# A change to a kernel

A Trainium2 kernel in Tile. Each change is traced through the code before it is run; then its result is given, and at the end why.

## The inputs

From the reference program:

~~~python
D_MODEL = 1024
BATCH = 1
SEQ = 256
DEPTH = 2
N_A = DEPTH // 2
N_B = DEPTH - N_A
N_DENSE = (DEPTH + 1) // 2
N_MOE = DEPTH // 2
GLA_HEADS = 4
GLA_DK = D_MODEL // 2 // GLA_HEADS
GLA_DV = D_MODEL // GLA_HEADS
GLA_QK = GLA_HEADS * GLA_DK
GLA_V = GLA_HEADS * GLA_DV
GLA_GATE_RANK = 16
GLA_GATE_NORM = 16.0
GLA_CHUNK = 64
GLA_IN = 2 * GLA_QK + GLA_V + GLA_GATE_RANK + GLA_V
SB_HEADS = 8
SB_HEAD_DIM = D_MODEL // SB_HEADS
SB_BLOCK = 128
FFN_DIM = 2816
N_EXPERTS = 8
TOP_K = 2
EXPERT_DIM = 3584
RMS_EPS = 1e-6
HEAD_DIM = 64
A_HEADS = 16
A_WIDTH = A_HEADS * HEAD_DIM
DILATED_PAIRS = ((128, 1), (512, 4), (2048, 16))
B_HEADS = D_MODEL // (2 * HEAD_DIM)
B_QK_WIDTH = 2 * B_HEADS * HEAD_DIM
B_V_DIM = 2 * HEAD_DIM
B_WIDTH = B_HEADS * B_V_DIM
IN_WIDTHS = (A_WIDTH, A_WIDTH, A_WIDTH, A_WIDTH,
             B_QK_WIDTH, B_QK_WIDTH, B_WIDTH, B_WIDTH,
             D_MODEL, D_MODEL)
IN_TOTAL = sum(IN_WIDTHS)
ROPE_THETA = 500000.0
ROPE_DIM = HEAD_DIM // 4
def setup_inputs(seed=0):
    out = dict(first_inputs(seed))
    for name, value in second_inputs(seed + 1).items():
        if name != "x":
            out[name + "_2"] = value
    return out
def setup_inputs(seed=0):
    import zlib
    import numpy as np
    out = dict(_drawn_inputs(seed))
    spreads = {}
    factors = {'norm_w_2': 3.996, 'lambda_k1_2': 3.127, 'subln_w_2': 8.0}
    for name, (base, spread) in spreads.items():
        noise = np.random.default_rng([zlib.crc32(name.encode()), seed]).standard_normal(out[name].shape)
        drawn = base * np.exp(spread * noise) if base else spread * noise
        out[name] = jnp.asarray(drawn.astype(out[name].dtype))
    for name, factor in factors.items():
        out[name] = (out[name] * factor).astype(out[name].dtype)
    return out
~~~

## The kernel

This version passes the check below. Parts that the changes do not touch are left out, as marked.

~~~python
import math
from contextlib import ExitStack
import numpy as np
import concourse.bass as bass
import concourse.tile as tile
from concourse import mybir
F32 = mybir.dt.float32
F32R = mybir.dt.float32r
I32 = mybir.dt.int32
AF = mybir.ActivationFunctionType
ALU = mybir.AluOpType
AX = mybir.AxisListType
P = 128
D = 1024
KT = D // P
S = 256
# ... lines 17 to 23 stand in the diff
NEG = -1e30
LOWEST = -3.0e38
def shape_constants():
    r = np.arange(P)
    a, b = r[:, None], r[None, :]
    same = (a // 64) == (b // 64)
    cols = {}
# ... lines 31 to 36 stand in the diff
    cols["gla_mask"] = np.where(a <= b, 1.0, 0.0)
    cols["sb_tri"] = np.where(a > b, -1.0, 0.0)
    cols["sb_mask"] = np.where(a < b, 1.0, 0.0)
    def rows(fn):
        out = np.zeros((P, 384))
# ... lines 42 to 44 left out
    def dil(d):
# ... lines 46 to 50 left out
    cols["causal"] = rows(lambda d: np.where(d >= 0, 0.0, NEG))
    inv = (1.0 / (np.float32(500000.0) ** (np.arange(0, 16, 2, dtype=np.float32) / np.float32(16)))).astype(np.float32)
    ang = np.arange(S, dtype=np.float32)[:, None] * inv[None, :]
    cos, sin = np.cos(ang), np.sin(ang)
    cc = np.concatenate([cos, cos], 1).reshape(2, P, 16).transpose(1, 0, 2).reshape(P, 32)
    ss = np.concatenate([-sin, sin], 1).reshape(2, P, 16).transpose(1, 0, 2).reshape(P, 32)
    cols["cos"], cols["sin"] = cc, ss
    at, parts, x = {}, [], 0
    for n, v in cols.items():
        at[n] = (x, x + v.shape[1])
        x += v.shape[1]
# ... lines 62 to 68 stand in the diff
LA = 3
RAW = 4
MORE = 6
NFIRST = 3
DELAYS = {"gla": ((1, 3), (1, 3)), "ffn": ((1, 3), (1, 3)), "sb": ((3, 3), (1, 3)), "moe": ((1, 3), (2, 3)),
# ... lines 74 to 79 left out
def whole(ctx, tc, T, out, tap):
    nc = tc.nc
    mm = nc.tensor.matmul
    V, A = nc.vector, nc.scalar
    act = A.activation
    cpool = ctx.enter_context(tc.tile_pool(name="consts", bufs=1))
    ring = ctx.enter_context(tc.tile_pool(name="ring", bufs=1))
    psum = ctx.enter_context(tc.tile_pool(name="psum", bufs=1, space=bass.MemoryType.PSUM))
    ctx.enter_context(tc.manual_schedule())
    ALL = slice(None)
    counter = [0]
    def nm(s):
        counter[0] += 1
        return f"{s}_{counter[0]}"
    def flat(t):
        return t.rearrange("p a b -> p (a b)")
    rings, ring_at, held = {}, {}, {}
    def deal(**kw):
        rings.clear()
        ring_at.clear()
        for k, v in kw.items():
            rings[k] = v
            ring_at[k] = 0
    def bank(which):
        r = rings[which]
        until(lambda: any(b not in held for b in r))
        return take_bank(which)
    def grab(which):
        while all(b in held for b in rings[which]):
            yield
        return take_bank(which)
    def take_bank(which):
        r = rings[which]
        while r[ring_at[which] % len(r)] in held:
            ring_at[which] += 1
        b = r[ring_at[which] % len(r)]
        ring_at[which] += 1
        held[b] = psum.tile([P, 512], F32, tag=f"b{b}", name=nm(f"ps{which}"), bufs=1)
        return held[b]
    def drop(*pss):
        for ps in pss:
            b = [b for b in held if held[b] is ps]
            assert len(b) == 1
            del held[b[0]]
    now = [0]
    procs = []
    def spawn(gen, delay=1):
        procs.append([now[0] + delay, gen])
# ... lines 128 to 133 left out
    def tick():
        now[0] += 1
        for p in list(procs):
            if p[0] <= now[0]:
                try:
                    p[0] = now[0] + (next(p[1]) or 1)
                except StopIteration:
                    procs.remove(p)
    def until(cond):
        for _ in range(10000):
            if cond():
                return
            tick()
        raise RuntimeError("never ready")
# ... lines 148 to 150 left out
    X = cpool.tile([P, 2, D], F32, name="X")
    gains = cpool.tile([P, len(GAINS), KT], F32, name="gains_sb")
    consts = {}
    def load_consts(pool, i, parts=None):
        names = CONST_GROUPS[i]
        c0, c1 = CONST_AT[names[0]][0], CONST_AT[names[-1]][1]
        t = pool.tile([P, c1 - c0], F32, name=f"consts{i}")
        for n in names:
            a, b = CONST_AT[n]
            consts[n] = t[:, a - c0:b - c0]
        cuts = [c0] + (parts or []) + [c1]
        return [(t[:, a - c0:b - c0], T["consts"][:, a:b]) for a, b in zip(cuts, cuts[1:])]
# ... lines 163 to 165 left out
    for half in range(2):
        for tt in range(2):
            hs = slice(half * 512, (half + 1) * 512)
            nc.sync.dma_start(X[:, tt, hs], T["x"][0, tt * P:(tt + 1) * P, hs])
    def C(n):
        return consts[n]
    ident = C("ident")
    ones = cpool.tile([P, P], F32, name="ones")
    nc.gpsimd.memset(ones, 1.0)
    def bc_rows(ap2d, n):
# ... lines 176 to 184 stand in the diff
        add(f"gla_k{j}", w, 0, 8, 512 + j * 256, 256)
        add(f"gla_q{j}", w, 0, 8, j * 256, 256)
    for n, c0 in (("v", 1024), ("r", 2064)):
        for j in range(2):
            for c in range(2):
# ... lines 190 to 198 left out
    add("ffn_d10", T["ffn_w_down"][0], 2560, 2, 0, D)
    for j in range(4):
        for n in "kqv" if j else "kvq":
            add(f"sb_{n}{j}", T["sb_w_q"][0] if n == "q" else T["sb_w_kv"], 0, 8, j * 256 + (D if n == "v" else 0), 256, n != "v")
# ... lines 203 to 219 stand in the diff
    for l in range(2):
        for ns in [SEGS[:NFIRST]] + [[n] for n in SEGS[NFIRST:]]:
            for c in range(2):
                for n in ns:
                    add(f"h{l}_{n}_{c}", T["w_in_2"][l], c * 512, 4, SEG_AT[n[:2]] * D + int(n[2]) * 512, 512)
        for n, ww in (("pa", "w_proj_a_2"), ("pb", "w_proj_b_2")):
            for j in range(2):
                for c in range(2):
                    add(f"h{l}_{n}{j}_{c}", T[ww][l], c * 512, 4, j * 512, 512)
        for c in range(2):
            for j in range(2):
                add(f"h{l}_o{j}_{c}", T["w_out_2"][l], c * 512, 4, j * 512, 512)
# ... lines 232 to 239 stand in the diff
            i = st["dma"]
            src, a, b, _ = plan[order[i]]
            pool_, tag, until_i = slot = free.pop(0)
            if i >= until_i:
# ... lines 244 to 266 stand in the diff
        i = st["hi"]
        his[i] = part_tile("whi", i, LA + 2)
        A.copy(his[i], part_of(i))
        st["hi"] += 1
    def lo_next():
        i = st["lo"]
        los[i] = part_tile("wlo", i, LA + 1)
# ... lines 274 to 292 stand in the diff
        st["pos"] += 1
        return his.pop(i), los.pop(i)
    def mm3(o, a, b, start, stop):
        mm(o, a[0], b[0], start=start, stop=False)
        mm(o, a[0], b[1], start=False, stop=False)
        mm(o, a[1], b[0], start=False, stop=stop)
    def sl(pair, *idx):
        return (pair[0][idx], pair[1][idx])
    def toks(tt):
        return slice(tt * P, (tt + 1) * P)
    def cols(j):
        return slice(j * 512, (j + 1) * 512)
# ... lines 305 to 311 left out
        V.tensor_scalar(t.bitcast(I32), v.bitcast(I32), 1, None, op0=ALU.logical_shift_right)
# ... lines 313 to 323 left out
    def pair_tile(pool, tag, bufs=1):
        return (pool.tile([P, KT, S], F32R, tag=tag + "h", name=nm(tag + "h"), bufs=bufs),
                pool.tile([P, KT, S], F32R, tag=tag + "l", name=nm(tag + "l"), bufs=bufs))
    def turn_half(j, src, dsts, which, gcols, dones, gap=1):
        while sum(b not in held for b in rings[which]) < 2:
            yield
        kps = (2 * j, 2 * j + 1)
        pss = [take_bank(which) for _ in kps]
        for kp, ps in zip(kps, pss):
# ... lines 333 to 337 left out
        for i, ((hi, lo), g) in enumerate(zip(dsts, gcols)):
            while i and len(dones[0]) < 2:
                yield
            for kp, ps in zip(kps, pss):
                ks = (kp * 2, kp * 2 + 1)
# ... lines 343 to 353 left out
    class Norm:
        def __init__(self, pool, dsts, which, gcols, delays, R=False):
# ... lines 356 to 360 left out
            self.rstd = pool.tile([P, 2], F32, tag="rs_y", name=nm("ry"))
            self.ready = False
            self.R = pool.tile([P, S], F32, tag="rfree", name=nm("rfree")) if R else None
        def start(self, j):
            turn, squares = self.delays[j]
# ... lines 366 to 393 left out
    def gain(i):
        return gains[:, i, :]
    def proj_T(name, xT, which):
        pb = bank(which)
        ps = pb.rearrange("p (c t) -> p c t", c=2)
        for c in range(2):
            wt = part(name, c)
# ... lines 401 to 405 left out
    def proj_T_first(names, xTs, which, norm):
        until(lambda: 0 in norm.done)
        pump(st["pos"])
        ws = [part(n, c, ahead=False) for n in names for c in range(2)]
        pss = [bank(which) for _ in ws]
# ... lines 411 to 417 left out
    def proj(segs, xT, which, norm=None, wait=False):
# ... lines 419 to 422 left out
        pss = {}
# ... lines 424 to 441 left out
    def out_proj(prefix, xT, done, which, nxt, rows=None):
        pss = {}
# ... lines 444 to 469 left out
    t_at = [0]
    def T_pair():
        t_at[0] += 1
        return pair_tile(cpool, f"T{t_at[0] % 2}")
    deal(w=[0, 1, 2, 3], m=[4, 5], a=[6, 7], t=[6, 7], n=[4, 5, 6, 7])
    load_more()
    with tc.tile_pool(name="gla", bufs=1) as pool:
# ... lines 477 to 483 left out
        at = pool.tile([P, 4, 2, P], F32, name="at")
# ... lines 485 to 487 left out
        xT = T_pair()
        norm = Norm(cpool, [xT], "n", [gain(G_ATT0)], DELAYS["gla"], R=True)
# ... lines 490 to 499 left out
        for io in [base_consts[1]] + load_consts(pool, 1):
# ... lines 501 to 514 left out
        had = set()
# ... lines 516 to 609 left out
            state = pool.tile([P, 2, 256], F32, tag="st", name=nm("st"), bufs=2)
# ... lines 611 to 655 left out
        rstd = norm.rstd
        for j in range(2):
            def gated(j, tt, ps):
                sg = pool.tile([P, 512], F32, tag="sg", name=nm("sg"), bufs=4)
# ... lines 660 to 670 left out
        xT = T_pair()
        norm = Norm(cpool, [xT], "n", [gain(G_FFN0)], DELAYS["ffn"], R=True)
# ... lines 673 to 678 left out
    more = ctx.enter_context(ExitStack())
    more_pool = more.enter_context(tc.tile_pool(name="more", bufs=1))
    free.extend((more_pool, f"more{i}", past_moe) for i in range(MORE))
    load_more()
    deal(f=[0, 1, 2, 3], d=[0, 1, 2, 3], w=[4, 5, 6, 7], t=[6, 7], n=[4, 5, 6, 7])
    with tc.tile_pool(name="ffn", bufs=1) as pool:
# ... lines 685 to 703 left out
                 pool.tile([P, 2, S], F32R, tag="hl", name=nm("hl"), bufs=2))
# ... lines 705 to 714 left out
        def down(j):
            until(lambda: j in hs_)
            h = hs_.pop(j)
            ws = {}
            steps = [(kk, half) for kk in range(2) for half in range(2)]
            if j == 10:
                ws = {kk: part(f"ffn_d{j}", kk) for kk in range(2)}
                steps = [(kk, half) for half in range(2) for kk in range(2)]
            for kk, half in steps:
                if kk not in ws:
                    ws[kk] = part(f"ffn_d{j}", kk)
                for tt in range(2):
                    if (tt, half) not in acc:
                        acc[tt, half] = bank("d")
                    mm3(acc[tt, half], sl(h, ALL, kk, toks(tt)), sl(ws[kk], ALL, 0, cols(half)), j == 0 and kk == 0, j == 10 and kk == 1)
                if j == 10 and kk == 1:
                    def add_in(half=half):
                        for tt in range(2):
                            V.scalar_tensor_tensor(X[:, tt, cols(half)], acc[tt, half], norm.rstd[:, tt:tt + 1], X[:, tt, cols(half)], ALU.mult, ALU.add)
                            drop(acc[tt, half])
                        nxt.start(half)
                    after(1, add_in)
                tick()
        first = proj_T_first(["ffn_g0", "ffn_u0"], [xT, xT], "f", norm)
# ... lines 739 to 746 left out
        nxt = Norm(cpool, [kvT, aT], "n", [gain(G_KV), gain(G_ATT1)], DELAYS["sb"], R=True)
        down(10)
        norm = nxt
    if tap("ffn", X):
        return
    deal(f=[0, 1, 2, 3], w=[0, 1, 2, 3], z=[4, 5], s=[6], o=[7], t=[6, 7], n=[4, 5, 6, 7])
    with tc.tile_pool(name="sb", bufs=1) as pool:
        for io in load_consts(pool, 2):
# ... lines 755 to 759 left out
        rstd = norm.rstd
# ... lines 761 to 764 left out
            V.tensor_mul(diag(t), diag(t), C("sb_mask").unsqueeze(1).to_broadcast([P, 2, P]))
        def stick(h, q, k, v):
# ... lines 767 to 790 left out
            wt = pool.tile([P, 384], F32, tag="wt", name=nm("wt"), bufs=3)
# ... lines 792 to 856 left out
                valued.add(j)
            after(1, ev)
        xT = T_pair()
        norm = Norm(cpool, [xT], "n", [gain(G_FFN1)], DELAYS["moe"])
# ... lines 861 to 867 stand in the diff
        sel = pool.tile([P, 2, NE], F32, name="sel")
        pos = pool.tile([P, 2, NE], F32, name="pos")
# ... lines 870 to 877 stand in the diff
                for i in range(2):
                    e = 2 * pr + i
                    V.tensor_scalar(pick[:, tt, i, :], C("iota"), pos[:, tt, e:e + 1], sel[:, tt, e:e + 1], op0=ALU.is_equal, op1=ALU.mult)
        def route():
            lp = yield from grab("y")
            for k in range(KT):
                while k // 4 not in norm.done:
                    yield
# ... lines 886 to 892 stand in the diff
            yield
# ... lines 894 to 900 stand in the diff
                V.tensor_tensor(eq[:, tt], other[tt], mine[tt], ALU.is_equal)
            for tt in range(2):
                V.tensor_tensor(gt[:, tt], other[tt], mine[tt], ALU.is_gt)
            V.tensor_mul(eq, eq, C("low").rearrange("p (a b) -> p a b", a=NE).unsqueeze(1).to_broadcast([P, 2, NE, NE]))
# ... lines 905 to 916 left out
            for tt in range(2):
                V.tensor_scalar(lg[:, tt, :], lg[:, tt, :], rstd[:, tt:tt + 1], None, op0=ALU.mult)
            for j in range(2):
                for tt in range(2):
                    act(xs[0][:, tt, cols(j)], X[:, tt, cols(j)], AF.Copy, scale=rstd[:, tt:tt + 1])
# ... lines 922 to 928 stand in the diff
                    V.scalar_tensor_tensor(xs[1][:, tt, cols(j)], X[:, tt, cols(j)], rstd[:, tt:tt + 1], xs[0][:, tt, cols(j)], ALU.mult, ALU.subtract)
                if j == 0:
                    top = pool.tile([P, 2], F32, name="top")
                    V.tensor_reduce(top, lg, AX.X, ALU.max)
# ... lines 933 to 939 left out
            yield 2
            V.tensor_mul(gates_, gates_, sel)
            gsum = pool.tile([P, 2], F32, name="gsum")
            V.tensor_reduce(gsum, gates_, AX.X, ALU.add)
# ... lines 944 to 966 stand in the diff
                if last:
                    evac(*last)
# ... lines 969 to 1112 stand in the diff
                return ps
            def raw_weights(shape):
# ... lines 1115 to 1121 stand in the diff
            x2, y = xy[:, 0, :].rearrange("p (k t) -> p k t", k=KT), xy[:, 1, :]
            for k in range(KT):
                ps = bank("t")
                for i in range(4):
# ... lines 1126 to 1132 stand in the diff
                    for c in range(2):
                        wf = raw_weights([P, 4, 512])
                        nc.sync.dma_start(wf, chunk(T[ww][0, e], c * 512, 4, g * 512, 512))
# ... lines 1136 to 1148 stand in the diff
                    nc.sync.dma_start(wf, chunk(T["moe_w_down"][0, e], g * 512 + c * 256, 2, 0, D))
# ... lines 1150 to 1162 stand in the diff
                    ps = bank("t")
                    mm(ps, p2T[:, toks(tt)], y[:, cols(half)], start=True, stop=True)
                    V.scalar_tensor_tensor(X[:, tt, cols(half)], ps, gates_[:, tt, e:e + 1], X[:, tt, cols(half)], ALU.mult, ALU.add)
        fgains = []
        def spread_gain():
            fgain = pool.tile([P, D], F32, tag="xs_hi", name="fgain")
            fgains.append(fgain)
            row = pool.tile([1, D], F32, tag="xs_lo", name="fgain_row")
# ... lines 1171 to 1208 stand in the diff
        V.tensor_mul(fg, gain(G_FIN), gain(G_N20))
        class TwoNorms(Norm):
            def squares(self, j):
                if j == 0:
# ... lines 1213 to 1236 left out
                self.ready = True
                while len(self.done) < 2:
                    yield
                for tt in range(2):
# ... lines 1241 to 1249 stand in the diff
    deal(n=[6, 7, 4, 5, 3], w=[0, 1, 2], w0=[0, 1, 2, 3, 4, 5], w4=[0, 1, 2, 3], c=[3, 4], o=[5], t=[6, 7])
    with tc.tile_pool(name="hyb", bufs=1) as pool:
        lvec = pool.tile([P, 4, 2, 64], F32, name="lvec")
        subln = pool.tile([P, 2, P], F32, name="subln")
# ... lines 1254 to 1277 left out
        def rope_T(src, dst, key, ready):
            x = src.rearrange("p t (h d) -> p t h d", h=8)
            cs = C("cos").rearrange("p (t d) -> p t d", t=2).unsqueeze(2).to_broadcast([P, 2, 8, 16])
# ... lines 1281 to 1336 left out
        for l in range(2):
            hT = norm.dsts[0]
            rq = pool.tile([P, 2], F32, tag="rq", name=nm("rq"))
            ya = pool.tile([P, 2, D], F32, tag="ya", name=nm("ya"))
            yb = pool.tile([P, 2, D], F32, tag="yb", name=nm("yb"))
# ... lines 1342 to 1344 left out
            ready, fin = set(), set()
            obank = {}
            def dilated_pair(q, k, v, den, j, i):
# ... lines 1348 to 1359 left out
                if i % 2:
# ... lines 1361 to 1363 left out
                    for tt in range(2):
                        c0 = j * 512 + (i - 1) * P
# ... lines 1366 to 1415 left out
            for n in SEGS:
# ... lines 1417 to 1420 left out
                    dst = pool.tile([P, 4, S], F32, tag=kind[0] + "T", name=nm(kind + "T"), bufs=2)
# ... lines 1422 to 1459 left out
                if len(SEGS) - SEGS.index(n) > len(SEGS) - NFIRST:
                    if SEGS.index(n) == NFIRST - 1:
                        proj(segs, hT, "w0", norm, wait=True)
# ... lines 1463 to 1498 left out
                xg = pool.tile([P, 2, D], F32, tag="yb", name="xg")
# ... lines 1500 to 1549 left out
def kernel(**inputs):
# ... lines 1551 to 1553 left out
    arrays, T = {}, {}
    for name, a in lay_out(inputs).items():
        arrays[f"in_{name}_dram"] = a
        T[name] = nc.dram_tensor(f"in_{name}_dram", a.shape, mybir.dt.from_np(a.dtype), kind="ExternalInput").ap()
# ... lines 1558 to 1562 left out
~~~

## The check

Each version is built for the chip and then run in the instruction-level simulator with its race detector on. The run must end, and the outputs must be finite and agree with the reference within bounds. A version can fail by a data race, a semaphore race, a deadlock, NaN or inf, wrong values, a read of memory that it has not written, or a refusal by the build. The simulator fills memory that was never written with NaN and refuses most reads of bytes that still belong to an earlier tile. Tile gives a tile its slot at its first write; tiles of one tag take their slots in the order in which the code first writes them, while other ready work may be reordered; a deadlock over slots is found when the kernel is built. The race detector takes semaphore waits and drains, with what follows from them, as order. Queue order serves between TensorE's matmuls and transposes, except in the row-tile case below; on another engine it does not order a compute instruction's write after an earlier compute instruction's read, whatever the distance. It also counts as data races, when nothing orders them, two engines on one PSUM bank and 32-partition quadrant, reads included; two matmuls from different row tiles of one tiling mode into one bank and quadrant; and two Pool instructions in which different Q7 cores both read or both write the same 16 partitions, the cores being counted from each operand's start partition. A wait on an engine's compute instruction covers its earlier compute instructions. Most reads of SBUF or PSUM bytes last written under another tensor's name are refused, padding included.

## Change 1, to the kernel above

~~~diff
--- before.py
+++ after.py
@@ -17,7 +17,11 @@
 F = 2816
 NE = 8
 ED = 3584
-NGRP = ED // 512
+HALF = ED // 2
+QUART = ED // 4
+NB = QUART // P
+SLOTS, BEYOND = 64, 32
+QCOL = (0, QUART - 512, QUART, HALF - 512)
 IN2 = 10 * D
 EPS = 1e-6
 SUBLN_EPS = 1e-5
@@ -31,6 +35,8 @@
     cols["ident"] = np.eye(P)
     cols["pos_tri"] = np.where(a < b, 1.0, 0.0)
     cols["iota"] = np.broadcast_to(b, (P, P))
+    cols["iota2"] = np.broadcast_to(b % SLOTS, (P, P))
+    cols["iota4"] = np.broadcast_to(SLOTS + b % BEYOND, (P, P))
     e = np.arange(NE)
     cols["low"] = np.broadcast_to((e[None, :] < e[:, None]).astype(float).reshape(1, 64), (P, 64))
     cols["gla_tri"] = np.where(same & (a <= b), 1.0 / 16.0, 0.0)
@@ -62,7 +68,7 @@
         parts.append(np.asarray(v, np.float32))
     return np.ascontiguousarray(np.concatenate(parts, 1)), at
 CONSTS, CONST_AT = shape_constants()
-CONST_GROUPS = [("ident", "pos_tri", "iota", "low"), ("gla_tri", "gla_mask"), ("sb_tri", "sb_mask"), ("dil", "causal", "cos", "sin")]
+CONST_GROUPS = [("ident", "pos_tri", "iota", "iota2", "iota4", "low"), ("gla_tri", "gla_mask"), ("sb_tri", "sb_mask"), ("dil", "causal", "cos", "sin")]
 GAINS = [("attn_norm", 0), ("ffn_norm", 0), ("kv_norm", None), ("attn_norm", 1), ("ffn_norm", 1),
          ("norm_w_2", 0), ("norm_w_2", 1), ("final_norm", None)]
 G_ATT0, G_FFN0, G_KV, G_ATT1, G_FFN1, G_N20, G_N21, G_FIN = range(8)
@@ -176,9 +182,11 @@
         return bass.AP(tensor=ap2d.tensor, offset=ap2d.offset, ap=[[0, P], [1, n]])
     def chunk(w, r0, a, c0, b):
         return w[r0:r0 + a * P, c0:c0 + b].rearrange("(a p) c -> p a c", p=P)
-    plan, order = {}, []
-    def add(name, w, r0, a, c0, b, by_cols=None):
+    plan, order, split = {}, [], []
+    def add(name, w, r0, a, c0, b, by_cols=None, whole=False):
         plan[name] = (chunk(w, r0, a, c0, b), a, b, b == 256 if by_cols is None else by_cols)
+        if not whole:
+            split.append(len(order))
         order.append(name)
     w = T["gla_w_in"][0]
     for j in range(2):
@@ -203,17 +211,17 @@
     for c in range(2):
         for j in range(2):
             add(f"sb_o{j}_{c}", T["sb_w_out"][0], c * 512, 4, j * 512, 512)
-    moe_steps = [(e, g) for e in range(NE) for g in range(NGRP)]
+    moe_steps = [(e, g) for e in range(NE) for g in range(2)]
+    def add_downs(e, g):
+        for c in range(NB):
+            add(f"moe_d{e}_{g}_{c}", T["moe_w_down"][0, e], g * HALF + c * 256, 2, 0, D, whole=True)
     for i, (e, g) in enumerate(moe_steps):
         for n, ww in (("g", T["moe_w_gate"]), ("u", T["moe_w_up"])):
-            for c in range(2):
-                add(f"moe_{n}{e}_{g}_{c}", ww[0, e], c * 512, 4, g * 512, 512)
-        for (e1, g1) in ([moe_steps[i - 1]] if i else []) + ([(e, g)] if i == len(moe_steps) - 1 else []):
-            for c in range(2):
-                if (e1, g1) == moe_steps[-1]:
-                    add(f"moe_d{e1}_{g1}_{c}", T["moe_w_down"][0, e1], g1 * 512, 4, c * 512, 512)
-                else:
-                    add(f"moe_d{e1}_{g1}_{c}", T["moe_w_down"][0, e1], g1 * 512 + c * 256, 2, 0, D)
+            for k in range(KT):
+                add(f"moe_{n}{e}_{g}_{k}", ww[0, e], k * P, 1, g * HALF, HALF, whole=True)
+        if i:
+            add_downs(*moe_steps[i - 1])
+    add_downs(*moe_steps[-1])
     SEGS = ["qa0", "ka0", "va0", "qa1", "ka1", "va1", "qb0", "kb0", "vb0", "qb1", "kb1", "vb1",
             "ga0", "ga1", "gb0", "gb1", "za0", "za1", "zb0", "zb1"]
     SEG_AT = {n: i for i, n in enumerate(["qa", "ka", "va", "za", "qb", "kb", "vb", "zb", "ga", "gb"])}
@@ -232,8 +240,8 @@
     raws, his, los = {}, {}, {}
     free = [(ring, f"raw{i}", len(order)) for i in range(RAW)]
     slot_of = {}
-    st = {"dma": 0, "hi": 0, "lo": 0, "pos": 0}
-    NPART = 2 * len(order)
+    st = {"dma": 0, "hi": 0, "lo": 0, "pos": 0, "whole": next(i for i, n in enumerate(order) if n.startswith("moe"))}
+    NPART = 2 * len(split)
     past_moe = 1 + max(i for i, n in enumerate(order) if n.startswith("moe"))
     def load_more():
         while free and st["dma"] < len(order):
@@ -244,23 +252,31 @@
                 continue
             slot_of[i] = slot
             t = pool_.tile([P, 2048], F32, tag=tag, name=nm("raw"), bufs=1)
+            to = t[:, 0:a * b].rearrange("p (a b) -> p a b", a=a)
             if i == 0:
                 for h in range(2):
-                    nc.sync.dma_start(t.rearrange("p (a b) -> p a b", a=a)[:, :, h * P:(h + 1) * P], src[:, :, h * P:(h + 1) * P])
-            elif i == past_moe - 1:
-                for h in range(2):
-                    nc.sync.dma_start(t.rearrange("p (a b) -> p a b", a=a)[:, h * 2:h * 2 + 2], src[:, h * 2:h * 2 + 2])
+                    nc.sync.dma_start(to[:, :, h * P:(h + 1) * P], src[:, :, h * P:(h + 1) * P])
             else:
-                nc.sync.dma_start(t.rearrange("p (a b) -> p a b", a=a), src)
-            raws[i] = t.rearrange("p (a b) -> p a b", a=a)
+                nc.sync.dma_start(to, src)
+            raws[i] = to
             st["dma"] += 1
+    def chunk_at(name):
+        i = order.index(name)
+        assert i == st["whole"], (name, order[st["whole"]])
+        st["whole"] += 1
+        return i, raws[i]
+    def let_go(chunks):
+        for i in chunks:
+            raws.pop(i)
+            free.append(slot_of.pop(i))
+        load_more()
     def part_of(i):
-        src, a, b, by_cols = plan[order[i // 2]]
+        src, a, b, by_cols = plan[order[split[i // 2]]]
         h = i % 2
-        t = raws[i // 2]
+        t = raws[split[i // 2]]
         return t[:, :, h * P:(h + 1) * P] if by_cols else t[:, h * a // 2:(h + 1) * a // 2, :]
     def part_tile(tag, i, bufs):
-        src, a, b, by_cols = plan[order[i // 2]]
+        src, a, b, by_cols = plan[order[split[i // 2]]]
         t = ring.tile([P, 1024], F32R, tag=tag, name=nm(tag), bufs=bufs)
         return t.rearrange("p (a b) -> p a b", a=a if by_cols else a // 2)
     def hi_next():
@@ -274,19 +290,19 @@
         V.tensor_sub(los[i], part_of(i), his[i])
         st["lo"] += 1
         if i % 2 == 1:
-            raws.pop(i // 2)
-            free.append(slot_of.pop(i // 2))
-            load_more()
+            let_go([split[i // 2]])
     def pump(pos):
-        while st["lo"] < min(pos + LA + 1, NPART):
+        def ready(n, ahead):
+            return st[n] < min(pos + ahead, NPART) and split[st[n] // 2] in raws
+        while ready("lo", LA + 1):
             if st["hi"] <= st["lo"]:
                 hi_next()
             lo_next()
-        while st["hi"] < min(pos + LA + 2, NPART):
+        while ready("hi", LA + 2):
             hi_next()
     def part(name, half, ahead=True, lag=0):
         i = st["pos"]
-        assert (order[i // 2], i % 2) == (name, half), (order[i // 2], name, half)
+        assert (order[split[i // 2]], i % 2) == (name, half), (order[split[i // 2]], name, half)
         if ahead:
             pump(i - lag)
         assert i in los
@@ -861,7 +877,7 @@
         out_proj("sb_o", oT, odone, "w", norm.start)
     if tap("sb", X):
         return
-    deal(w=[0, 1, 2, 3], y=[4, 5], t=[6, 7], n=[4, 5, 6, 7, 0, 1, 2, 3], fg=[0, 1], fy=[2, 3])
+    deal(w=[0, 1, 2, 3], o=[4], y=[5], z=[6], s=[7, 2, 3], t=[4, 7], n=[4, 5, 6, 7, 0, 1, 2, 3], fg=[0, 1], fy=[2, 3])
     with tc.tile_pool(name="moe", bufs=1) as pool:
         rstd = norm.rstd
         lg = pool.tile([P, 2, NE], F32, name="lg")
@@ -870,8 +886,9 @@
         xs = (pool.tile([P, 2, D], F32R, name="xs_hi"), pool.tile([P, 2, D], F32R, name="xs_lo"))
         gates_ = pool.tile([P, 2, NE], F32, name="gates_")
         most_i = pool.tile([P, 1], I32, name="most_i")
-        picks, picksT = {}, {}
-        had = set()
+        picks = {}
+        zeros = pool.tile([P, BEYOND], F32, name="zeros")
+        nc.gpsimd.memset(zeros, 0.0)
         def pick_pair(pr):
             pick = picks[pr] = pool.tile([P, 2, 2, P], F32R, tag="pick", name=nm("pick"))
             for tt in range(2):
@@ -886,7 +903,7 @@
                 mm3(lp[0:NE, 0:S], sl(wr, ALL, k), sl(xT, ALL, k), k == 0, k == KT - 1)
                 if k % 4 == 3:
                     yield
-            lT = pool.tile([NE, S], F32, tag="s", name="lT", bufs=2)
+            lT = ring.tile([NE, S], F32, tag="wlo", name="lT", bufs=LA + 1)
             V.tensor_copy(lT, lp[0:NE, 0:S])
             for tt in range(2):
                 nc.tensor.transpose(lp[:, S + tt * NE:S + (tt + 1) * NE], lT[:, toks(tt)], ident[0:NE, 0:NE])
@@ -894,7 +911,7 @@
             V.tensor_copy(flat(lg), lp[:, S:S + 2 * NE])
             drop(lp)
             rank = pool.tile([P, 2, NE], F32, name="rank")
-            gt, eq = (pool.tile([P, 2, NE, NE], F32, tag="s", name=n, bufs=2) for n in ("gt", "eq"))
+            gt, eq = (ring.tile([P, 2, NE, NE], F32, tag="wlo", name=n, bufs=LA + 1) for n in ("gt", "eq"))
             other = [lg[:, tt, :].unsqueeze(1).to_broadcast([P, NE, NE]) for tt in range(2)]
             mine = [lg[:, tt, :].unsqueeze(2).to_broadcast([P, NE, NE]) for tt in range(2)]
             for tt in range(2):
@@ -922,7 +939,6 @@
                 if j == 0:
                     V.tensor_copy(flat(pos), ps[:, 0:2 * NE])
                     pick_pair(0)
-                    had.add("pick")
                 else:
                     act(gates_, gates_, AF.Exp)
                 for tt in range(2):
@@ -944,23 +960,23 @@
             V.reciprocal(gsum, gsum)
             V.tensor_mul(gates_, gates_, gsum.unsqueeze(2).to_broadcast([P, 2, NE]))
         xes, done_k = {}, {}
-        free.append((pool, "extra", past_moe))
+        free.extend((pool, f"extra{i}", past_moe) for i in range(2))
         load_more()
         def gather(pr, gap):
             pick = picks[pr]
-            xe = xes[pr] = T_pair() if pr == 0 else pair_tile(cpool, f"T{t_at[0] % 2}")
+            if pr == 0:
+                t_at[0] += 1
+            xe = xes[pr] = cpool.tile([P, KT, S], F32, tag=f"T{t_at[0] % 2}{'hl'[pr % 2]}", name=nm("xe"))
             done_k[pr] = 0
             def evac(kp, pb):
                 ks = (2 * kp, 2 * kp + 1)
                 for kk in ks:
-                    act(xe[0][:, kk, :], pb[:, (kk % 2) * S:(kk % 2 + 1) * S], AF.Copy, scale=gain(G_FFN1)[:, kk:kk + 1])
-                for kk in ks:
-                    V.scalar_tensor_tensor(xe[1][:, kk, :], pb[:, (kk % 2) * S:(kk % 2 + 1) * S], gain(G_FFN1)[:, kk:kk + 1], xe[0][:, kk, :], ALU.mult, ALU.subtract)
+                    act(xe[:, kk, :], pb[:, (kk % 2) * S:(kk % 2 + 1) * S], AF.Copy, scale=gain(G_FFN1)[:, kk:kk + 1])
                 drop(pb)
                 done_k[pr] = 2 * kp + 2
             last = None
             for kp in range(KT // 2):
-                pb = yield from grab("t")
+                pb = yield from grab("s")
                 for k in (2 * kp, 2 * kp + 1):
                     for i in range(4):
                         mm(pb[:, (k % 2) * S:(k % 2 + 1) * S], xs[i % 2][:, i // 2, k * P:(k + 1) * P], flat(pick[:, i // 2]), start=i == 0, stop=i == 3)
@@ -969,144 +985,147 @@
                 last = kp, pb
                 yield gap
             evac(*last)
-            if pr == 0:
-                yield from turn_picks(pr)
-        def turn_picks(pr):
-            pb = yield from grab("t")
-            for e in range(2):
-                for tt in range(2):
-                    nc.tensor.transpose(pb[:, e * S + tt * P:e * S + (tt + 1) * P], picks[pr][:, tt, e, :].bitcast(F32), ident)
-            yield
-            picksT[pr] = pool.tile([P, 2, S], F32R, tag="pickT", name=nm("pickT"))
-            V.tensor_copy(flat(picksT[pr]), pb)
+        picksT = {}
+        def turn_picks(e):
+            pd = pool.tile([P, 2, 2, P], F32, tag="pd", name=nm("pd"))
+            for i, n in enumerate(("iota2", "iota4")):
+                for tt in range(2):
+                    V.tensor_scalar(pd[:, i, tt, :], C(n), pos[:, tt, e:e + 1], sel[:, tt, e:e + 1], op0=ALU.is_equal, op1=ALU.mult)
+            yield
+            pb = yield from grab("s")
+            for i in range(2):
+                for tt in range(2):
+                    nc.tensor.transpose(pb[:, i * S + tt * P:i * S + (tt + 1) * P], pd[:, i, tt, :], ident)
+            yield
+            picksT[e] = pool.tile([P, 2, S], F32, tag="pickT", name=nm("pickT"), bufs=2)
+            V.tensor_copy(flat(picksT[e]), pb)
             drop(pb)
-        def scatter(e, ys, nxt, halves=(0, 1)):
+        def scatter(e, y, z, nxt, ring_):
+            ys = pool.tile([P, 512], F32, tag="ys", name=nm("ys"))
+            zs = pool.tile([P, 256], F32, tag="zs", name=nm("zs"))
+            V.tensor_copy(ys, y)
+            A.copy(zs, z[:, 0:256])
+            drop(y, z)
+            yield
+            pT = picksT.pop(e)
+            pbs = {}
+            for tt in range(2):
+                while sum(b not in held for b in rings[ring_]) < 2:
+                    yield
+                for half in range(2):
+                    pbs[tt, half] = take_bank(ring_)
+                for half in range(2):
+                    r = slice(half * 64, half * 64 + 64)
+                    mm(pbs[tt, half], pT[r, 0, toks(tt)], ys[r, :], start=True, stop=False)
+                for q in (0, 2, 1, 3):
+                    r = slice(q * 32, q * 32 + 32)
+                    mm(pbs[tt, q // 2][:, q % 2 * 256:q % 2 * 256 + 256], pT[r, 1, toks(tt)], zs[r, :], start=False, stop=q % 2 == 1)
+                yield
+                if not nxt:
+                    for half in range(2):
+                        V.scalar_tensor_tensor(X[:, tt, cols(half)], pbs[tt, half], gates_[:, tt, e:e + 1], X[:, tt, cols(half)], ALU.mult, ALU.add)
+                        drop(pbs[tt, half])
             if nxt:
-                last = pool.tile([P, 2, D], F32R, tag="xs_lo", name="last")
-            for half in range(2):
-                while half not in halves:
-                    yield
-                if nxt:
-                    yh = [last[:, i, cols(half)] for i in range(2)]
-                else:
-                    yh = [pool.tile([P, 512], F32R, tag=n, name=nm(n)) for n in ("yh", "yl")]
-                A.copy(yh[0], ys[half])
-                V.tensor_sub(yh[1], ys[half], yh[0])
-                drop(ys[half])
-                yield 2
-                pbs = []
-                for tt in range(2):
-                    pb = yield from grab("t")
-                    pbs.append(pb)
-                    for i in range(2):
-                        mm(pb, picksT[e // 2][:, e % 2, toks(tt)], yh[i], start=i == 0, stop=i == 1)
-                yield
-                for tt in range(2):
-                    V.scalar_tensor_tensor(X[:, tt, cols(half)], pbs[tt], gates_[:, tt, e:e + 1], X[:, tt, cols(half)], ALU.mult, ALU.add)
-                drop(*pbs)
-                if nxt:
+                for half in range(2):
+                    for tt in range(2):
+                        V.scalar_tensor_tensor(X[:, tt, cols(half)], pbs[tt, half], gates_[:, tt, e:e + 1], X[:, tt, cols(half)], ALU.mult, ALU.add)
+                        drop(pbs[tt, half])
                     nxt(half)
             scattered.add(e)
+        def beyond(e, work, otherwise=None):
+            work()
         def up(e, g, n):
-            ps = bank("w")
-            for c in range(2):
-                for half in range(2):
-                    wt = part(f"moe_{n}{e}_{g}_{c}", half)
-                    for kk in range(2):
-                        k = c * 4 + half * 2 + kk
-                        until(lambda: done_k.get(e // 2, 0) > k)
-                        mm3(ps, sl(xes[e // 2], ALL, k, toks(e % 2)), sl(wt, ALL, kk), k == 0, k == KT - 1)
+            xe = xes[e // 2]
+            c0 = e % 2 * P
+            mine, more_ = slice(c0, c0 + SLOTS), slice(c0 + SLOTS, c0 + SLOTS + BEYOND)
+            pss = [bank("w"), bank("w")]
+            po = None
+            for kb in range(2):
+                ws = []
+                for k in range(4 * kb, 4 * kb + 4):
+                    until(lambda: done_k.get(e // 2, 0) > k)
+                    ws.append(chunk_at(f"moe_{n}{e}_{g}_{k}"))
+                    w_ = ws[-1][1][:, 0, :]
+                    for ps, a, b in ((pss[0], 0, 512), (pss[1], 512, QUART)):
+                        for half in range(2):
+                            mm(ps[half * 64:half * 64 + 64, 0:b - a], xe[:, k, mine], w_[:, half * QUART + a:half * QUART + b],
+                               start=k == 0, stop=k == KT - 1)
                     tick()
-            return ps
-        hTs, ys, scattered, halves_done = {}, {}, set(), set()
-        def gate_and_turn(e, g, gps, ups):
-            s = pool.tile([P, 512], F32, tag="s", name=nm("s"), bufs=2)
-            act(s, gps, AF.Silu)
-            drop(gps)
-            yield from times_and_turn(e, g, s, ups)
-        def times_and_turn(e, g, s, ups):
+                if po is None:
+                    po = bank("o")
+                def work():
+                    for j, (_, w_) in enumerate(ws):
+                        k = 4 * kb + j
+                        for q in range(4):
+                            mm(po[q * 32:q * 32 + 32, :], xe[:, k, more_], w_[:, 0, QCOL[q]:QCOL[q] + 512], start=k == 0, stop=k == KT - 1)
+                beyond(e, work)
+                let_go(i for i, _ in ws)
+                tick()
+            return pss, po
+        hTs, ys, scattered = {}, {}, set()
+        def gate_and_turn(e, g, gates, ups):
+            pss, po = gates
+            s = ring.tile([P, QUART], F32, tag="wlo", name=nm("s"), bufs=LA + 1)
+            so = ring.tile([P, 512], F32, tag="wlo", name=nm("so"), bufs=LA + 1)
+            act(s[:, 0:512], pss[0], AF.Silu)
+            act(s[:, 512:QUART], pss[1][:, 0:QUART - 512], AF.Silu)
+            drop(*pss)
+            act(so, po, AF.Silu)
+            drop(po)
             while not ups:
                 yield
-            yield
-            V.tensor_mul(s, s, ups[0])
-            drop(ups[0])
-            yield 3
-            yield from turn(e, g, s)
-        def turn(e, g, s):
-            hT = (pool.tile([P, 4, P], F32R, tag="hTh", name=nm("hTh"), bufs=2), pool.tile([P, 4, P], F32R, tag="hTl", name=nm("hTl"), bufs=2))
-            pb = yield from grab("t")
-            for i in range(4):
-                nc.tensor.transpose(pb[:, i * P:(i + 1) * P], s[:, i * P:(i + 1) * P], ident)
-            yield
-            A.copy(flat(hT[0]), pb)
-            yield
-            V.tensor_sub(flat(hT[1]), pb, flat(hT[0]))
-            drop(pb)
-            hTs[e, g] = hT
-        def all_rows(g, ups):
-            pg = proj_rows(f"moe_g0_{g}")
-            def gates():
-                sg = [pool.tile([P, 512], F32, tag="s", name=nm("s"), bufs=2) for _ in range(2)]
-                while done_k.get(0, 0) < 8:
-                    yield
-                for tt in range(2):
-                    act(sg[tt], pg[tt], AF.Silu, scale=rstd[:, tt:tt + 1])
-                drop(*pg)
-                h = [[pool.tile([P, 512], F32R, tag=n, name=nm("hd"), bufs=2) for _ in range(2)] for n in ("hTh", "hTl")]
-                for tt in range(2):
-                    A.copy(h[0][tt], sg[tt])
-                yield
-                for tt in range(2):
-                    V.tensor_sub(h[1][tt], sg[tt], h[0][tt])
-                while "pick" not in had:
-                    yield
-                yield 2
-                pb = yield from grab("t")
-                for i in range(4):
-                    mm(pb, picks[0][:, i // 2, 0, :], h[i % 2][i // 2], start=i == 0, stop=i == 3)
-                yield
-                s = pool.tile([P, 512], F32, tag="s", name=nm("s"), bufs=2)
-                V.tensor_copy(s, pb)
+            pss, po = ups
+            V.tensor_mul(s[:, 0:512], s[:, 0:512], pss[0])
+            V.tensor_mul(s[:, 512:QUART], s[:, 512:QUART], pss[1][:, 0:QUART - 512])
+            drop(*pss)
+            V.tensor_mul(so, so, po)
+            drop(po)
+            yield 2
+            hT = ring.tile([P, NB, P], F32, tag="whi", name=nm("hT"), bufs=LA + 2)
+            hTo = ring.tile([P, 4, P], F32, tag="whi", name=nm("hTo"), bufs=LA + 2)
+            for i, (src, dst) in enumerate(((s[:, 0:512], hT[:, 0:4, :]), (s[:, 512:QUART], hT[:, 4:NB, :]), (so, hTo))):
+                n = dst.shape[1]
+                pb = yield from grab("s")
+                for b in range(n):
+                    nc.tensor.transpose(pb[:, b * P:(b + 1) * P], src[:, b * P:(b + 1) * P], ident)
+                yield
+                (A.copy if i % 2 else V.tensor_copy)(flat(dst), pb[:, 0:n * P])
                 drop(pb)
-                yield from times_and_turn(0, g, s, ups)
-            spawn(gates())
-        def proj_rows(name):
-            pss = [bank("w"), bank("w")]
-            for c in range(2):
-                until(lambda: c in norm.done)
-                for half in range(2):
-                    wt = part(f"{name}_{c}", half)
-                    for tt in range(2):
-                        for kk in range(2):
-                            k = c * 4 + half * 2 + kk
-                            mm3(pss[tt], sl(xT, ALL, k, toks(tt)), sl(wt, ALL, kk), k == 0, k == KT - 1)
-                        tick()
-            return pss
+            hTs[e, g] = hT, hTo
         def down(e, g, nxt=None):
             until(lambda: (e, g) in hTs)
-            hT = hTs.pop((e, g))
+            hT, hTo = hTs.pop((e, g))
             if g == 0:
-                ys[e] = [bank("y"), bank("y")]
-            if nxt:
-                spawn(scatter(e, ys[e], nxt, halves_done))
-                for half in range(2):
-                    for c in range(2):
-                        wt = part(f"moe_d{e}_{g}_{half}", c, lag=2)
-                        for kk in range(2):
-                            mm3(ys[e][half], sl(hT, ALL, c * 2 + kk), sl(wt, ALL, kk), False, c + kk == 2)
-                        tick()
-                    halves_done.add(half)
-                return
-            for c in range(2):
-                for kk in range(2):
-                    wt = part(f"moe_d{e}_{g}_{c}", kk, lag=1 if e == NE - 1 and g == NGRP - 2 else 0)
-                    i = c * 2 + kk
-                    for half in range(2):
-                        mm3(ys[e][half], sl(hT, ALL, i), sl(wt, ALL, 0, cols(half)), g == 0 and i == 0, g == NGRP - 1 and i == 3)
+                ys[e] = [bank("y"), bank("z")]
+            y, z = ys[e]
+            for cs in ((0, 1, 2, 3), (4, 5, 6)):
+                ws = []
+                for c in cs:
+                    ws.append(chunk_at(f"moe_d{e}_{g}_{c}"))
+                    for a in range(2):
+                        h, i = divmod(2 * c + a, NB)
+                        for half in range(2):
+                            mm(y[half * 64:half * 64 + 64, :], hT[:, i, h * 64:h * 64 + 64], ws[-1][1][:, a, cols(half)],
+                               start=(g, c, a) == (0, 0, 0), stop=(g, c, a) == (1, NB - 1, 1))
                     tick()
-            if g == NGRP - 1:
-                spawn(scatter(e, ys.pop(e), nxt))
-        def second(e):
+                def work():
+                    for c, (_, w_) in zip(cs, ws):
+                        for a in range(2):
+                            h, i = divmod(2 * c + a, NB)
+                            o = 2 * h + (i >= 4)
+                            b = i - (3 if i >= 4 else 0)
+                            for q in range(4):
+                                mm(z[q * 32:q * 32 + 32, 0:256], hTo[:, b, o * 32:o * 32 + 32], w_[:, a, q * 256:(q + 1) * 256],
+                                   start=(g, c, a) == (0, 0, 0), stop=(g, c, a) == (1, NB - 1, 1))
+                def nothing():
+                    for q in range(4):
+                        mm(z[q * 32:q * 32 + 32, 0:256], zeros, xes[e // 2][:, 0, :], start=True, stop=True)
+                beyond(e, work, nothing if (g, cs[0]) == (0, 0) else None)
+                let_go(i for i, _ in ws)
+                tick()
+            if g == 1:
+                spawn(scatter(e, *ys.pop(e), nxt, "l" if nxt else "s"))
+        def second(e, first):
             def bank(which):
                 ps = take_bank(which)
                 drop(ps)
@@ -1115,7 +1134,7 @@
                 return cpool.tile(shape, F32, tag=f"T{(t_at[0] + 1) % 2}h", name=nm("wf"))
             p2 = pool.tile([P, 2, P], F32R, tag="pick", name=nm("p2"))
             sh = pool.tile([P, 2], F32, tag="sh", name=nm("sh"))
-            V.tensor_scalar(sh, pos[:, :, e], -float(P), None, op0=ALU.add)
+            V.tensor_scalar(sh, pos[:, :, e], -float(first), None, op0=ALU.add)
             for tt in range(2):
                 V.tensor_scalar(p2[:, tt, :], C("iota"), sh[:, tt:tt + 1], sel[:, tt, e:e + 1], op0=ALU.is_equal, op1=ALU.mult)
             xy = cpool.tile([P, 2, D], F32, tag=f"T{(t_at[0] + 1) % 2}l", name=nm("xy"))
@@ -1126,7 +1145,7 @@
                     mm(ps[:, 0:P], xs[i % 2][:, i // 2, k * P:(k + 1) * P], p2[:, i // 2, :], start=i == 0, stop=i == 3)
                 act(x2[:, k, :], ps[:, 0:P], AF.Copy, scale=gain(G_FFN1)[:, k:k + 1])
             yb = [bank("fy"), bank("fy")]
-            for g in range(NGRP):
+            for g in range(ED // 512):
                 gu = []
                 for ww in ("moe_w_gate", "moe_w_up"):
                     o = bank("fg")
@@ -1136,13 +1155,13 @@
                         for kk in range(4):
                             mm(o, x2[:, c * 4 + kk, :], wf[:, kk, :], start=c + kk == 0, stop=c * 4 + kk == KT - 1)
                     gu.append(o)
-                h = pool.tile([P, 512], F32, tag="s", name=nm("s"), bufs=2)
+                h = ring.tile([P, 512], F32, tag="wlo", name=nm("s"), bufs=LA + 1)
                 act(h, gu[0], AF.Silu)
                 V.tensor_mul(h, h, gu[1])
                 ps = bank("t")
                 for i in range(4):
                     nc.tensor.transpose(ps[:, i * P:(i + 1) * P], h[:, i * P:(i + 1) * P], ident)
-                hT = pool.tile([P, 4, P], F32, tag="s", name=nm("hTf"), bufs=2)
+                hT = ring.tile([P, 4, P], F32, tag="wlo", name=nm("hTf"), bufs=LA + 1)
                 V.tensor_copy(flat(hT), ps)
                 for c in range(2):
                     wf = raw_weights([P, 2, D])
@@ -1150,13 +1169,13 @@
                     for kk in range(2):
                         for half in range(2):
                             i = c * 2 + kk
-                            mm(yb[half], hT[:, i, :], wf[:, kk, cols(half)], start=g == 0 and i == 0, stop=g == NGRP - 1 and i == 3)
+                            mm(yb[half], hT[:, i, :], wf[:, kk, cols(half)], start=g == 0 and i == 0, stop=g == ED // 512 - 1 and i == 3)
             for half in range(2):
                 V.tensor_copy(y[:, cols(half)], yb[half])
             ps = bank("t")
             for tt in range(2):
                 nc.tensor.transpose(ps[:, toks(tt)], p2[:, tt, :].bitcast(F32), ident)
-            p2T = pool.tile([P, S], F32, tag="s", name=nm("p2T"), bufs=2)
+            p2T = ring.tile([P, S], F32, tag="wlo", name=nm("p2T"), bufs=LA + 1)
             V.tensor_copy(p2T, ps[:, 0:S])
             for tt in range(2):
                 for half in range(2):
@@ -1171,38 +1190,38 @@
             A.dma_start(row, T["final_norm"].unsqueeze(0))
             yield 8
             for j in range(2):
-                ps = yield from grab("t")
+                ps = yield from grab("s")
                 mm(ps, ones[0:1, :], row[:, cols(j)], start=True, stop=True)
                 yield
                 V.tensor_copy(fgain[:, cols(j)], ps)
                 drop(ps)
         spawn(route(), 0)
         tick()
-        ups = []
-        all_rows(0, ups)
         until(lambda: 0 in xes)
-        free.extend((cpool, f"T{(t_at[0] + 1) % 2}{x}", order.index(f"moe_g{NE - 1}_2_0")) for x in "hl")
+        free.extend((cpool, f"T{(t_at[0] + 1) % 2}{x}", order.index("moe_g6_0_0")) for x in "hl")
         load_more()
-        ups.append(up(0, 0, "u"))
-        prev = (0, 0)
-        for e, g in moe_steps[1:]:
-            if g == 3 and e == NE - 1:
+        prev = None
+        for e, g in moe_steps:
+            if (e, g) == (NE - 2, 1):
                 drain()
-                with tc.If(nc.values_load(most_i[0:1, 0:1], min_val=0, max_val=S) > P):
-                    for e2 in range(NE):
-                        second(e2)
-            if (e, g) == (NE - 1, 4):
+                most_v = nc.values_load(most_i[0:1, 0:1], min_val=0, max_val=S)
+                for first in (SLOTS + BEYOND, SLOTS + BEYOND + P):
+                    with tc.If(most_v > first):
+                        for e2 in range(NE):
+                            second(e2, first)
+            if (e, g) == (NE - 1, 0):
                 spawn(spread_gain())
-            if g == 5 and e % 2 == 1 and e < NE - 1:
+            if g == 0 and e % 2 and e < NE - 1:
                 pick_pair(e // 2 + 1)
-            if g == 2 and e % 2 == 0 and e:
-                spawn(turn_picks(e // 2))
-            gps, ups = up(e, g, "g"), []
-            spawn(gate_and_turn(e, g, gps, ups))
-            ups.append(up(e, g, "u"))
-            if g == NGRP - 1 and e % 2 == 1 and e < NE - 1:
+            if g == 1:
+                spawn(turn_picks(e))
+            gates, ups = up(e, g, "g"), []
+            spawn(gate_and_turn(e, g, gates, ups))
+            ups.extend(up(e, g, "u"))
+            if g == 1 and e % 2 == 1 and e < NE - 1:
                 spawn(gather(e // 2 + 1, 1), 0)
-            down(*prev)
+            if prev:
+                down(*prev)
             prev = (e, g)
         hT0 = T_pair()
         fg = cpool.tile([P, KT], F32, name="fg")
@@ -1241,9 +1260,11 @@
                     yield 3
                     V.tensor_scalar(X[:, tt, :], self.xf[:, tt, :], res[:, tt:tt + 1], None, op0=ALU.mult)
         rings["n"] = [0, 1, 2, 3]
+        rings["l"], ring_at["l"] = [7, 4, 5, 6], 0
         norm = TwoNorms(cpool, [hT0], "n", [fg], DELAYS["hyb0"])
         down(*prev, norm.start)
         until(lambda: NE - 1 in scattered)
+        pump(st["pos"])
     more.close()
     if tap("moe", X):
         return
~~~

### Trace

1. Hunks in order.
- Constants: HALF=1792, QUART=896, NB=7, SLOTS=64, BEYOND=32, QCOL=(0,384,896,1280).
- New consts `iota2`, `iota4`; group 0 grows by 256 fp32 columns.
- `add` gains `whole`; `split` lists the chunks that are still split into hi/lo.
- MoE plan: gate/up chunks [P,1,1792], down chunks [P,2,1024], all whole.
- `st["whole"]`, `chunk_at`, `let_go`, guarded `pump`; the DMA goes to `t[:, 0:a*b]`.
- `deal`: o=[4], y=[5], z=[6], s=[7,2,3], t=[4,7].
- `zeros`; `lT`, `gt`, `eq` move to tag "wlo"; two "extra" raw slots.
- `gather`: `xe` is one F32 tile on tag T?h or T?l, ring "s".
- `turn_picks(e)`: `pd`, `pickT` bufs=2.
- `scatter`: `ys`, `zs`, matmuls on partition slices of 64 and 32.
- `up`, `gate_and_turn`, `down`: column-tiled fp32 matmuls; `s`/`so` on "wlo", `hT`/`hTo` on "whi".
- `second(e, first)` under two `tc.If`; ring "l"; final `pump`.

2. Plan pointer. Does `chunk_at` follow `order`? The plan is g(0,0), u(0,0), g(0,1), u(0,1), d(0,0), ... and ends with d(7,1). The main loop runs `up g`, `up u`, `down(*prev)`, then a final `down(*prev, norm.start)`. The two sequences are equal, so the assert holds. At most 4 chunks are held before `let_go`. Slots are RAW 4 + MORE 6 + 2 extra, so `raws[i]` exists when it is fetched. `pump` stops at the first split chunk not in `raws`, and the last `pump(st["pos"])` restarts it for the hybrid layers.

3. Layout in `up`. `pss[0]` partitions h*64.. hold columns h*896+0..512, and `pss[1]` holds h*896+512..896 (384 columns, within a bank). Each half has its own `start=k==0` in its own quadrants. The Trainium skill, "PSUM — Partial Sum Buffer", states that groups in different quadrants of one bank are independent. `po` quadrant q holds columns QCOL[q]..+512: 0..512, 384..896, 896..1408, 1280..1792. All of these matmuls read K=128 rows from partition 0, so they are column tiles of one row tile.

4. Layout in `down`. Row block 2c+a = 7h+i pairs `hT[:, i, h*64:..]` with weight rows (7h+i)*128: c=0,a=0 gives (0,0); c=3,a=1 gives (1,0); c=6,a=1 gives (1,6). For the overflow, i=4 gives o=2h+1 and b=1, column 384+128=512=4*128; i=6 gives b=3, 384+384=768=6*128. The indices agree. `y` holds output half `half` on partitions half*64.., and `z` holds quarter q on partitions q*32... `nothing` is never called, because `beyond` only runs `work()`.

5. Bank bookkeeping. Can `until` stall on o=[4]? The up projection, which also takes `bank("o")`, starts while the gate's `po` is held. `gate_and_turn` drops it after `act(so, po, AF.Silu)` and before `while not ups`, so it frees. Ring "s" shares banks 2 and 3 with "w"; `grab` yields until bank 7 or one of those frees. Before the `tc.If`, `drain()` runs the pending scatter and `turn_picks`. `y`/`z` in banks 5 and 6 stay open for expert 6, and `second` uses only t=[4,7], fg=[0,1], fy=[2,3]; no overlap with 5 or 6.

6. Tag rings. "wlo" has 4 slots of 4096 bytes; `s` is 3584 bytes and `so` 2048, and both are dead after the transposes. "whi" has 5 slots; each step makes 2 tiles, read by `down` one step later, so at most 4 are live plus leftovers. Whether `los`/`his` hold prefetched hybrid parts during MoE depends on `let_go` and `pump` calls; `part` is not called in MoE, and the hybrid chunks are not in `raws` at its start, so none do. `xe` for pair 1 goes to the other letter of the same T index, which avoids waiting on pair 0.

7. Slot coverage. `iota2` matches pos = b%64 for pos<64, duplicated on both halves. `iota4` matches pos 64..95, repeated four times. `second` covers 96..223 and 224..351 through `sh = pos - first`. Every position up to 256 is covered once. `zs` copies `z[:, 0:256]`, all 128 partitions written in step 4.

8. `scatter`, TensorE order for tt=0, e=0. Banks A=`pbs[0,0]`, B=`pbs[0,1]`.
- `mm(pbs[tt, half], pT[r, 0, ...], ys[r, :], start=True, stop=False)`: half 0 reads partitions 0..63 into A, all 128 output partitions. Half 1 reads partitions 64..127 into B.
- The loop `for q in (0, 2, 1, 3)` with `r = slice(q * 32, q * 32 + 32)` and output `pbs[tt, q // 2][:, q % 2 * 256:...]`:
 - q=0: rows 0..31, bank A, columns 0..256
 - q=2: rows 64..95, bank B, columns 0..256
 - q=1: rows 32..63, bank A, columns 256..512
 - q=3: rows 96..127, bank B, columns 256..512
The lhsT `pT[r, 1, toks(tt)]` has 128 columns, so each matmul writes all four quadrants.

9. Is q=0 ordered against q=1? The Trainium skill, "TensorE: Matmul & The Clock Gate", states that the row of the tile position follows the start partition of the operands, and that matmuls in distinct row groups run concurrently, a few nanoseconds apart. So q=0 (row 0) and q=1 (row 32) are different row tiles of the same 32-row mode. Both write bank A in the same quadrants. Their columns are disjoint, so no data dependency joins them. Both are TensorE instructions on one PSUM tile, and the printed lines put no wait, drain or other-engine step between them; the first `yield` follows q=3. The interleaving (0,2,1,3) only inserts one more matmul in queue order, and the check excludes queue order across row tiles. The PSUM page warns that two row tiles of one tiling mode writing one bank and quadrant collide, and that software must synchronise them. The pair q=2 and q=3 on bank B has the same shape. This is the counted race.

10. Remaining places. The arithmetic of step 8 is sound apart from the race: `start=True` on the 64-row matmul sets the bits over all 512 columns, and the later ones accumulate. Row start 96 is among the listed positions 0/32/64/96. Fp32 operands replace the hi/lo pairs, so precision is not reduced on the printed lines. SBUF: added 1 KiB consts, 8 KiB extra slot, `pd` 2 KiB, `pickT` +2 KiB, `ys`/`zs` 3 KiB; removed "s" 4 KiB, "hTh"/"hTl" 8 KiB, "yh"/"yl" 4 KiB. Growth is near zero and the total cannot be formed. The body of `route` around `most_i` is partly left out.

11. Weighing. Steps 2 to 7 close. The first `scatter`, spawned by `down(0,1)`, issues the unordered row-tile pair on every schedule, before the `tc.If` and regardless of data. A build refusal over space or slots would come earlier but nothing printed shows one. The forecast is a data race on a PSUM bank between the q=0 and q=1 matmuls.

Verdict before the run: it fails with a data race (chance of passing: 14 in 100).

### Result

The version failed with a data race.

~~~text
PsumBankConflict: PSUM bank conflict (core 0): PE WRITE(pss_736_5158) and the earlier PE WRITE(pss_736_5158) both use PSUM bank 7, partitions 0-31, and nothing orders them: the earlier instruction is PE instruction #3344 and engine PE is only synchronized with PE instructions through #3333. PSUM collision: two Tensor Engine matmuls from different row tiles (stationary operands at SBUF partitions 0 and 32, tiling mode 32x128) write the same PSUM bank quadrant (partitions 0-127 and 0-127) without ordering. The PE array runs different row tiles of one tiling mode concurrently; on trn2 this is NRT error 1004 (PSUM_COLLISION) at 4 or more fp32 columns per matmul and silently wrong sums at 1-2 columns.
Prior Instruction I-5162 :  PE Matmult wait:S[Activation_49]>=320 out=[dt.float32@pss_736_5158_set:[[512, 128], [1, 256]]] in=[dt.float32@zs_734_5146_set:[[256, 32], [1, 256]], dt.float32@pickT_655_4550_set+256:[[512, 32], [1, 128]]] start_tensor_calc=False stop_tensor_calc=False tile_size=(32, 128) tile_position=(0, 0) 
Current Instruction I-5164 :  PE Matmult out=[dt.float32@pss_736_5158_set+256:[[512, 128], [1, 256]]] in=[dt.float32@zs_734_5146_set+8192:[[256, 32], [1, 256]], dt.float32@pickT_655_4550_set+16640:[[512, 32], [1, 128]]] start_tensor_calc=False stop_tensor_calc=True tile_size=(32, 128) tile_position=(32, 0)  update:S[PE_49]+=13
~~~

## Trying a fix

Step 9 found it: I-5162 (tile_position (0, 0)) is q=0, I-5164 (tile_position (32, 0)) is q=1, both 32x128 into pss_736_5158, bank 7. Each bank needs one 32-row tile: bank q takes quarter q for both token halves. Bank B's q=2 and q=3 are mended likewise.

~~~diff
--- before.py
+++ after.py
@@ -1010,25 +1010,29 @@
             pT = picksT.pop(e)
             pbs = {}
-            for tt in range(2):
+            def add_half(half):
+                for q in (2 * half, 2 * half + 1):
+                    qc = slice(q * 256, q * 256 + 256)
+                    for tt in range(2):
+                        V.scalar_tensor_tensor(X[:, tt, qc], pbs[q][:, tt * 256:tt * 256 + 256], gates_[:, tt, e:e + 1], X[:, tt, qc], ALU.mult, ALU.add)
+                    drop(pbs[q])
+            for half in range(2):
                 while sum(b not in held for b in rings[ring_]) < 2:
                     yield
-                for half in range(2):
-                    pbs[tt, half] = take_bank(ring_)
-                for half in range(2):
-                    r = slice(half * 64, half * 64 + 64)
-                    mm(pbs[tt, half], pT[r, 0, toks(tt)], ys[r, :], start=True, stop=False)
-                for q in (0, 2, 1, 3):
-                    r = slice(q * 32, q * 32 + 32)
-                    mm(pbs[tt, q // 2][:, q % 2 * 256:q % 2 * 256 + 256], pT[r, 1, toks(tt)], zs[r, :], start=False, stop=q % 2 == 1)
+                for q in (2 * half, 2 * half + 1):
+                    pbs[q] = take_bank(ring_)
+                r = slice(half * 64, half * 64 + 64)
+                for q in (2 * half, 2 * half + 1):
+                    rq = slice(q * 32, q * 32 + 32)
+                    yc = slice(q % 2 * 256, q % 2 * 256 + 256)
+                    for tt in range(2):
+                        o = pbs[q][:, tt * 256:tt * 256 + 256]
+                        mm(o, pT[r, 0, toks(tt)], ys[r, yc], start=True, stop=False)
+                        mm(o, pT[rq, 1, toks(tt)], zs[rq, :], start=False, stop=True)
                 yield
                 if not nxt:
-                    for half in range(2):
-                        V.scalar_tensor_tensor(X[:, tt, cols(half)], pbs[tt, half], gates_[:, tt, e:e + 1], X[:, tt, cols(half)], ALU.mult, ALU.add)
-                        drop(pbs[tt, half])
+                    add_half(half)
             if nxt:
                 for half in range(2):
-                    for tt in range(2):
-                        V.scalar_tensor_tensor(X[:, tt, cols(half)], pbs[tt, half], gates_[:, tt, e:e + 1], X[:, tt, cols(half)], ALU.mult, ALU.add)
-                        drop(pbs[tt, half])
+                    add_half(half)
                     nxt(half)
             scattered.add(e)
~~~

Each bank now sees one 64-row tile and one 32-row tile, so no two row tiles of one mode share it. The second start comes after the first group has ended, as in gather. Bank counts stay two per round, four in ring "l", and SBUF is unchanged. The risks are the mixed pair of modes at rows 0 and 32, which the check's wording permits, and a later fault that the early stop hid. Chance of passing: 72 in 100.

The patched version passed the check.

The run confirms that the simulator accepts the new order, a 64-row and a 32-row tile in one bank included; the patched version was not run on a chip. The patch cures the fault and adds no wait. "Each bank now sees one 64-row tile and one 32-row tile" holds for each PSUM tile only: ring "s" has three banks for four quarters, so one bank can serve two of them, and there the later tile's first write waits for the additions that read the earlier tile. It gives up the wide pieces: `scatter` issues eight 256-column `ys` matmuls instead of four of 512, and eight additions into `X` instead of four. The q=2 and q=3 pair was not tested alone.

## Why change 1 failed

The deciding rule is in the message and in the Trainium skill, "PSUM — Partial Sum Buffer": different row tiles of one tiling mode must not write one bank and quadrant unordered. The message puts error 1004 at 4 or more fp32 columns per matmul. These matmuls write 256, so a chip would likely be harmed too (not run).

Before the change, the matmuls in `scatter` took `picksT` and `yh` without slicing them by partition, so there was one row tile.

The trace in hindsight. Steps 8 and 9 decided it.

Step 2 is false in "RAW 4 + MORE 6 + 2 extra": `free.extend((cpool, ...) for x in "hl")` adds two, giving 14 until `moe_g6_0_0`.

Step 5 is false in "stay open for expert 6": the `tc.If` opens in loop step (6,1), before `down(6,0)` takes `bank("y")` and `bank("z")`. The `turn_picks` of expert 6 is also spawned only after the `tc.If`, so `drain()` does not run it.

Step 5 rested on the left-out `drain`, and step 6's "`part` is not called in MoE" partly on left-out lines. Step 11's expert 0 is likely; the message does not name it.

The failing version reached the simulator, which settles the doubts over space and slots for it, and the patched version passed.

To carry over. When a change slices matmul operands by partition, list for each PSUM bank the start partitions of the operands that write it. Two starts in one tiling mode on the same bank and quadrant need an order other than the queue's between them, such as a wait (which a read of the first tile before the bank is reused can bring) or a drain, even with disjoint columns or another matmul issued in between.
